# A change to a kernel

A Trainium2 kernel in Tile for eight cores. Each change is traced through the code before it is run; then its result is given, and at the end why.

## The inputs

From the reference program:

~~~python
D_MODEL = 1024
BATCH = 1
SEQ = 256
DEPTH = 2
GRID_W = 64
CTX_LEN = 256
RET_HEADS = 4
RET_QK_HEAD = 128
RET_V_HEAD = 256
RET_QK_WIDTH = RET_HEADS * RET_QK_HEAD
RET_V_WIDTH = RET_HEADS * RET_V_HEAD
CONV_WIDTH = 1024
CONV_TAPS = 3
D_FF = 2816
CHUNK = 128
N_MOD = 9
ROPE_BASE = 10000.0
NORM_EPS = 1e-6
IN_SECTIONS = (RET_QK_WIDTH, RET_V_WIDTH, RET_QK_WIDTH, RET_V_WIDTH, CONV_WIDTH, CONV_WIDTH, CONV_WIDTH, D_MODEL, D_MODEL)
IN_WIDTH = 2 * RET_QK_WIDTH + 2 * RET_V_WIDTH + 3 * CONV_WIDTH + 2 * D_MODEL
KV_WIDTH = RET_QK_WIDTH + RET_V_WIDTH
kernel_name = "hybrid_retention_shortconv_macaron_dit"
_drawn_inputs = setup_float32
def setup_float32(seed: int = 0) -> dict:
    key = jax.random.key(0)
    ks = jax.random.split(key, 20)
    def nrm(k, shape, scale=1.0):
        return jax.random.normal(k, shape, jnp.float32) * scale
    base_decay = jnp.log1p(-jnp.power(2.0, -5.0 - jnp.arange(RET_HEADS, dtype=jnp.float32)))
    return {
        "x": nrm(ks[0], (BATCH, SEQ, D_MODEL)),
        "c": nrm(ks[1], (BATCH, D_MODEL)),
        "ctx": nrm(ks[2], (BATCH, CTX_LEN, D_MODEL)),
        "c_ctx": nrm(ks[3], (D_MODEL,)),
        "norm_w": 1.0 + nrm(ks[4], (DEPTH, 3, D_MODEL), 0.05),
        "w_mod": nrm(ks[5], (DEPTH, D_MODEL, N_MOD * D_MODEL), 0.3 * D_MODEL ** -0.5),
        "b_mod": nrm(ks[6], (DEPTH, N_MOD * D_MODEL), 0.02),
        "ffn1_w_up": nrm(ks[7], (DEPTH, D_MODEL, 2 * D_FF), D_MODEL ** -0.5),
        "ffn1_w_down": nrm(ks[8], (DEPTH, D_FF, D_MODEL), D_FF ** -0.5),
        "w_in": nrm(ks[9], (DEPTH, D_MODEL, IN_WIDTH), D_MODEL ** -0.5),
        "ret_log_decay": base_decay[None, None, :] * (1.0 + nrm(ks[10], (DEPTH, 2, RET_HEADS), 0.05)),
        "conv_w": nrm(ks[11], (DEPTH, CONV_TAPS, CONV_WIDTH), CONV_TAPS ** -0.5),
        "w_ret_out": nrm(ks[12], (DEPTH, RET_V_WIDTH, D_MODEL), RET_V_WIDTH ** -0.5),
        "w_conv_out": nrm(ks[13], (DEPTH, CONV_WIDTH, D_MODEL), CONV_WIDTH ** -0.5),
        "w_out": nrm(ks[14], (DEPTH, D_MODEL, D_MODEL), D_MODEL ** -0.5),
        "ffn2_w_up": nrm(ks[15], (DEPTH, D_MODEL, 2 * D_FF), D_MODEL ** -0.5),
        "ffn2_w_down": nrm(ks[16], (DEPTH, D_FF, D_MODEL), D_FF ** -0.5),
        "final_norm_w": 1.0 + nrm(ks[17], (D_MODEL,), 0.05),
    }
def setup_float32(seed=0):
    import zlib
    import numpy as np
    out = dict(_drawn_inputs(seed))
    spreads = {}
    factors = {'c_ctx': 3.007, 'norm_w': 2.982}
    for name, (base, spread) in spreads.items():
        noise = np.random.default_rng([zlib.crc32(name.encode()), seed]).standard_normal(out[name].shape)
        drawn = base * np.exp(spread * noise) if base else spread * noise
        out[name] = __import__('jax').numpy.asarray(drawn.astype(out[name].dtype))
    for name, factor in factors.items():
        out[name] = (out[name] * factor).astype(out[name].dtype)
    return out
def setup_inputs():
    return {k: jnp.asarray(v).astype(jnp.bfloat16) for k, v in setup_float32(0).items()}
~~~

## The kernel

This version passes the check below. Lines that stand in the diff are not repeated here, as marked.

~~~python
import math
import numpy as np
import concourse.bass as bass
from concourse import mybir
from concourse.kernels.custom_comms import mesh
BF = mybir.dt.bfloat16
F32 = mybir.dt.float32
I32 = mybir.dt.int32
ACT = mybir.ActivationFunctionType
OP = mybir.AluOpType
G8 = [list(range(8))]
P, KT, T, TS = 128, 8, 256, 32
FF = 352
# ... lines 14 to 19 stand in the diff
    return {"x": (None, ax, None), "ctx": (None, ax, None)}
def rope_tables():
    n_freq = 32
    inv = (10000.0 ** (-np.arange(n_freq, dtype=np.float32) / n_freq)).astype(np.float32)
    tok = np.arange(256)
    cos = np.zeros((128, 256), np.float32)
    sin = np.zeros((128, 256), np.float32)
    for blk, pos in ((0, tok // 64), (64, tok % 64)):
        ang = pos[None, :].astype(np.float32) * inv[:, None]
        cos[blk:blk + 32] = np.cos(ang)
        cos[blk + 32:blk + 64] = np.cos(ang)
        sin[blk:blk + 32] = -np.sin(ang)
        sin[blk + 32:blk + 64] = np.sin(ang)
    return cos, sin
def rel_tables():
    j = np.arange(128)[:, None, None]
    rf = np.zeros((2, 128, 4, 128), np.float32)
    rb = np.zeros((2, 128, 4, 128), np.float32)
    mf = np.zeros((2, 128, 4, 128), np.float32)
    mb = np.zeros((2, 128, 4, 128), np.float32)
    for half in range(2):
        i = half * 128 + np.arange(128)[None, None, :]
        jt = np.arange(2)[None, :, None]
        key = jt * 128 + j
        rf[half, :, 0:2] = i + 256 - key
        rb[half, :, 0:2] = 256 - i + key
        mf[half, :, 0:2] = 1.0
        mb[half, :, 0:2] = 1.0
        rf[half, :, 2:4] = np.maximum(i - key, 0)
        rb[half, :, 2:4] = np.maximum(key - i, 0)
        mf[half, :, 2:4] = (i >= key)
        mb[half, :, 2:4] = (key >= i)
    return np.concatenate([rf, rb], 2).reshape(2, 128, 1024), np.concatenate([mf[:, :, 2:], mb[:, :, 2:]], 2).reshape(2, 128, 512)
def kernel(tc, ins, outs):
    nc = tc.nc
    out = outs[0]
    cos_np, sin_np = rope_tables()
    rel_np, msk_np = rel_tables()
    rot_np = np.stack([np.concatenate([cos_np, sin_np, cos_np[:, a:a + 128], sin_np[:, a:a + 128]], 1) for a in (0, 128)])
# ... lines 59 to 64 stand in the diff
    cst = np.concatenate([np.eye(128, dtype=np.float32), perm], 1).astype(ml_dtypes.bfloat16)
    cst_d = nc.inline_tensor(cst, name="cst_tab")
    import contextlib
    with contextlib.ExitStack() as es:
        wp = es.enter_context(tc.sbuf_pool(name="wp", bufs=1))
        cp = es.enter_context(tc.sbuf_pool(name="cp", bufs=1))
        ap = es.enter_context(tc.sbuf_pool(name="ap", bufs=2))
        pA = es.enter_context(tc.psum_pool(name="pA", bufs=5))
# ... lines 73 to 83 stand in the diff
        nc.vector.memset(warm[:], 0.0)
        cc = cp.tile([18, 128], BF, name="cc")
        ld(cc[0:8, :], ins["c"][0].rearrange("(k p) -> k p", p=128))
        ld(cc[8:16, :], ins["c_ctx"][:].rearrange("(k p) -> k p", p=128))
        bm = [ins["b_mod"][l].rearrange("(t p) -> t p", p=128) for l in range(2)]
        ld(cc[16:18, :], bm[0][bass.ds(sp_pid * 2, 2), :])
        cst_t = cp.tile([128, 256], BF, name="cst_t")
        nc.scalar.dma_start(out=cst_t[:], in_=cst_d[:, :])
        ident = cst_t[:, 0:128]
        permt = cst_t[:, 128:256]
        xin = {}
        for s, nm in (("x", "x"), ("c", "ctx")):
# ... lines 96 to 106 stand in the diff
        wm0 = ins["w_mod"][0].rearrange("(k p) m -> p k m", p=128)
        wm1 = ins["w_mod"][1].rearrange("(k p) m -> p k m", p=128)
        for k in range(0, 8, 4):
            ld(wmA[:, k:k + 4], wm0[:, k:k + 4, bass.ds(sp_pid * 256, 256)])
        st = cp.tile([78, 128], BF, name="st")
        ld(st[0:48, :], ins["norm_w"].rearrange("l i (k p) -> (l i k) p", p=128))
        ld(st[48:56, :], ins["final_norm_w"].rearrange("(k p) -> k p", p=128))
# ... lines 114 to 160 stand in the diff
                ld(wo[:, a:a + 512], ins["w_out"][l][bass.ds(sp_pid * 128, 128), a:a + 512])
# ... lines 162 to 176 stand in the diff
            clk["t"] += max(n, 64) / 1950.0
# ... lines 178 to 183 stand in the diff
            return s + str(turn[s])
        ones = cp.tile([128, 128], BF, name="ones")
# ... lines 186 to 191 stand in the diff
        nc.scalar.activation(cT[:], pt[:, 0:16].rearrange("p (c k) -> p k c", c=2), ACT.Silu)
        vecA = cp.tile([128, 2], F32, name="vecA")
        nc.vector.tensor_copy(vecA[:], pt[:, 16:18])
        xr = {}
        for s in ("x", "c"):
            px = pB.tile([128, 8, 32], BF, name="px", tag="pb")
            for k in range(8):
                nc.tensor.transpose(px[:, k, :], xin[s][:, k * 128:(k + 1) * 128], cst_t[0:32, 0:32])
            xr[s] = cp.tile([128, 8, 32], F32, name="xr_" + s)
            nc.vector.tensor_copy(xr[s][:], px[:])
        def mods(wt, n, bias, name):
            ps = pB.tile([128, n, 2], F32, name="psmod", tag="pm", bufs=1)
            for t in range(n):
                for k in range(8):
                    mm(ps[:, t, :], wt[:, k, t * 128:(t + 1) * 128], cT[:, k, :], k == 0, k == 7, 2)
                if t % 3 == 2:
                    yield 0.0
            sd = cp.tile([128, n * 2], F32, name="sd_" + name)
            nc.vector.tensor_tensor(sd[:].rearrange("p (t c) -> p t c", c=2), ps[:], bias.unsqueeze(2).to_broadcast([128, n, 2]), OP.add)
            rv = cp.tile([128, 8, n * 2], F32, name="rv_" + name)
            mesh.tile_mesh_allgather_device(tc, rv[:], sd[:], "R p f -> S p R f", replica_groups=G8, stream="m")
            MV[name] = rv[:].rearrange("p r (t c) -> p (r t) c", c=2)
        MV = {}
        AB = {}
        def derive(l, i, s, mv, base):
            ci = 0 if s == "x" else 1
            sh = mv[:, base:base + 8, ci]
            sc = mv[:, base + 8:base + 16, ci]
            A = cp.tile([128, 8], F32, name="A_%d%d%s" % (l, i, s))
            w = vec[:, (l * 3 + i) * 8:(l * 3 + i) * 8 + 8]
            nc.vector.scalar_tensor_tensor(A[:], sc, 1.0, w, OP.add, OP.mult)
            AB[l, i, s] = (A, sh)
        GT = {}
        def derive_gate(l, i, s, mv, base):
            ci = 0 if s == "x" else 1
            g = cp.tile([128, 8], F32, name="G_%d%d%s" % (l, i, s))
            nc.vector.tensor_scalar(g[:], mv[:, base:base + 8, ci], 0.5, None, OP.mult)
# ... lines 229 to 242 stand in the diff
            sq = ap.tile([128, 8, 32], BF, name="sq", tag="sq")
# ... lines 244 to 253 stand in the diff
            if B is None:
                nc.vector.tensor_tensor(send, xa[:], rb, OP.mult)
# ... lines 256 to 273 stand in the diff
            A, B = AB[0, 0, s]
            sd = ap.tile([128, 256], BF, name="ysend", tag="ysend")
            nc.vector.tensor_tensor(xa[:], xa[:], bc_f(A[:]), OP.mult)
            nc.vector.tensor_tensor(sd[:].rearrange("p (k t) -> p k t", k=8), xa[:], bc_f(B), OP.add)
            yb = ap.tile([128, 8, 256], BF, name="yb", tag="b4", bufs=8)
            mesh.tile_mesh_allgather_device(tc, yb[:], sd[:], "R p f -> S p R f", replica_groups=G8, stream=strm(s))
            Y[s] = yb[:].rearrange("p r (k t) -> p r k t", k=8)
        def masks():
            lg = cp.tile([128, 4], F32, name="lg")
            nc.vector.tensor_copy(lg[:], lgb[:])
            lns = cp.tile([128, 1], F32, name="lns")
            nc.vector.memset(lns[:], -0.5 * math.log(128.0))
            for l in range(2):
                e = [ap.tile([128, 512], F32, name="dexp%d" % d, tag="mg", bufs=2) for d in range(2)]
                for d in range(2):
                    nc.scalar.activation(e[d][:], rmt[:, d * 512:(d + 1) * 512], ACT.Exp, scale=lg[:, 2 * l + d:2 * l + d + 1], bias=lns[:])
                    nc.vector.tensor_tensor(e[d][:, 256:512], e[d][:, 256:512], rmt[:, 1024 + d * 256:1280 + d * 256], OP.mult)
                dm = cp.tile([128, 512], F32, name="DM%d" % l)
                nc.vector.tensor_tensor(dm[:], e[0][:], e[1][:], OP.add)
                DM.append(dm)
            nc.scalar.activation(warm[:], warm[:], ACT.Silu)
        def norm_gather(s, l, i):
            A, B = AB[l, i, s]
            sd = ap.tile([128, 256], BF, name="ysend", tag="ysend")
            yield from norm_send(s, A[:], B, sd[:].rearrange("p (k t) -> p k t", k=8))
            yb = ap.tile([128, 8, 256], BF, name="yb", tag="b4", bufs=8)
            mesh.tile_mesh_allgather_device(tc, yb[:], sd[:], "R p f -> S p R f", replica_groups=G8, stream=strm(s))
            Y[s] = yb[:].rearrange("p r (k t) -> p r k t", k=8)
            yield L_NORM
# ... lines 303 to 309 stand in the diff
            acc(ps[:], lambda r: ident, lambda r: ar[:, r, :], 256)
            psv = ps[:].rearrange("p (k t) -> p k t", k=8)
            if late_gate is not None:
                tmp = ap.tile([128, 8, 32], F32, name="tmpu", tag="e1", bufs=8)
                nc.vector.tensor_tensor(tmp[:], psv, bc_f(late_gate()), OP.mult)
                nc.vector.tensor_tensor(xr[s][:], xr[s][:], tmp[:], OP.add)
            else:
                nc.vector.tensor_tensor(xr[s][:], xr[s][:], psv, OP.add)
        def evac_rows(ds, q, ps, gate):
            dst = ds[:].rearrange("p s (m t) -> p s m t", t=32)
            src = ps[:].rearrange("p (m s t) -> p s m t", m=2, s=8)
            if gate is None:
                (nc.scalar.copy if q % 2 else nc.vector.tensor_copy)(dst[:, :, 2 * q:2 * q + 2, :], src)
                return
            m = 2 * q
            nc.vector.tensor_scalar(dst[:, :, m, :], src[:, :, 0, :], gate[:, m:m + 1], None, OP.mult)
            nc.scalar.activation(dst[:, :, m + 1, :], src[:, :, 1, :], ACT.Copy, scale=gate[:, m + 1:m + 2])
        def full(ps):
            return ps.rearrange("p (r t) -> p r t", r=8)
        def ffn(s, l, f):
            i = 0 if f == 1 else 2
            y = Y[s]
            wu, wd = W["u", l, f], W["d", l, f]
            hh = ap.tile([128, 3, 256], BF, name="hh", tag="hh")
            for m in range(3):
                z = KSZ[m]
                ps = pA.tile([128, 512], F32, name="psup", tag="pa")
                for ab in range(2):
                    acc(full(ps[0:z, ab * 256:(ab + 1) * 256]), lambda k: wu[:, ab, k, m * 128:m * 128 + z], lambda k: y[:, :, k, :], 256)
                sa = ap.tile([128, 256], F32, name="sa", tag="e1", bufs=8)
                nc.scalar.activation(sa[0:z], ps[0:z, 0:256], ACT.Silu)
                nc.vector.tensor_tensor(hh[0:z, m], sa[0:z], ps[0:z, 256:512], OP.mult)
                yield L_ACT if m == 2 else 0.0
            late = l == 0 and f == 1
            gate = None if late else GT[l, i, s]
            ds = ap.tile([128, 8, 256], BF, name="ds", tag="b4", bufs=8)
            for q in range(4):
                ps = pA.tile([128, 512], F32, name="psdn", tag="pa")
                for j in range(2):
# ... lines 349 to 355 stand in the diff
        def rope(dst, tb, cos, sin, n):
            pr = pB.tile([128, 256], F32, name="prope", tag="pb")
            mm(pr[:, 0:n], permt, tb, True, True, n)
            t1 = ap.tile([128, 256], F32, name="rt1", tag="e1", bufs=8)
            nc.vector.tensor_tensor(t1[:, 0:n], tb, cos, OP.mult)
            t2 = ap.tile([128, 256], F32, name="rt2", tag="e1", bufs=8)
            nc.vector.tensor_tensor(t2[:, 0:n], pr[:, 0:n], sin, OP.mult)
            nc.vector.tensor_tensor(dst, t1[:, 0:n], t2[:, 0:n], OP.add)
        def proj_k(s, l):
            wk = W["m", l][0]
            y = Y[s]
            ps = pA.tile([128, 512], F32, name="psk", tag="pa")
            acc(full(ps[:, 0:256]), lambda k: wk[:, k], lambda k: y[:, :, k, :], 256)
            kT = ap.tile([128, 256], BF, name="kT", tag="kT_" + s, bufs=1)
            if s == "x":
                kb = ap.tile([128, 256], BF, name="kb", tag="e1", bufs=8)
                nc.scalar.copy(kb[:], ps[:, 0:256])
                return kT, kb
            nc.scalar.copy(kT[:], ps[:, 0:256])
            return kT, None
        def proj_v(s, l):
            wv = W["m", l][1]
            y = Y[s]
            ps = pA.tile([128, 512], F32, name="psv", tag="pa")
            for dt in range(2):
                acc(full(ps[:, dt * 256:(dt + 1) * 256]), lambda k: wv[:, k, dt * 128:(dt + 1) * 128], lambda k: y[:, :, k, :], 256)
            vT = ap.tile([128, 2, 256], BF, name="vT", tag="e1", bufs=8)
            nc.scalar.copy(vT[:].rearrange("p a b -> p (a b)"), ps[:])
            return vT
        def flip_v(s, vT):
            vv = ap.tile([128, 2, 256], BF, name="vv", tag="vv_" + s, bufs=1)
            pv = pB.tile([128, 512], BF, name="pv", tag="pb")
            for tt in range(2):
                for dt in range(2):
                    nc.tensor.transpose(pv[:, tt * 256 + dt * 128:tt * 256 + (dt + 1) * 128], vT[:, dt, tt * 128:(tt + 1) * 128], ident)
                    clk["t"] += 0.07
            nc.scalar.copy(vv[:].rearrange("p a b -> p (a b)"), pv[:])
            return vv
        def ctx_kv(l):
            kT, _ = proj_k("c", l)
            vT = proj_v("c", l)
            yield L_ACT
            KV["c", l] = (kT, flip_v("c", vT))
            EV["kv", l] = clk["t"] + 1.0
        def mixer(s, l):
            y = Y[s]
            wk, wv, wq, wg, wc, wro, wco, wo = W["m", l]
            yh = ap.tile([128, 4, 8, 32], BF, name="yh", tag="yh", bufs=1)
# ... lines 404 to 409 stand in the diff
            acc(ps[:, 0:128].rearrange("p (r t) -> p r t", r=4), lambda k: wq[:, k], lambda k: yh[:, :, k, :], 128)
            qT = ap.tile([128, 128], BF, name="qT", tag="qT")
            if s == "x":
                rope(kT[:], kb[:], cos_k, sin_k, 256)
                qb = ap.tile([128, 128], BF, name="qb", tag="qb")
# ... lines 415 to 420 stand in the diff
                EV["kv", l] = clk["t"] + 1.0
            psc = pA.tile([128, 512], F32, name="psc", tag="pa")
            for j, c in enumerate((1, 2)):
                acc(full(psc[:, j * 256:(j + 1) * 256]), lambda k: wc[:, c, k], lambda k: y[:, :, k, :], 256)
            if s == "x":
                rope(qT[:], qb[:], cos_q, sin_q, 128)
            cs = ap.tile([128, 256], F32, name="cs", tag="e1", bufs=8)
            nc.scalar.copy(cs[:], psc[:, 0:256])
            u = ap.tile([128, 258], F32, name="u", tag="e1", bufs=8)
            nc.vector.memset(u[:, 0:1], 0.0)
            nc.vector.memset(u[:, 257:258], 0.0)
            nc.vector.tensor_tensor(u[:, 1:257], cs[:], psc[:, 256:512], OP.mult)
            cw = [vec[:, 56 + l * 3 + t:57 + l * 3 + t] for t in range(3)]
            cy = ap.tile([128, 256], F32, name="cy", tag="e1", bufs=8)
            nc.vector.tensor_scalar(cy[:], u[:, 0:256], cw[0], None, OP.mult)
            nc.vector.scalar_tensor_tensor(cy[:], u[:, 1:257], cw[1], cy[:], OP.mult, OP.add)
            nc.vector.scalar_tensor_tensor(cy[:], u[:, 2:258], cw[2], cy[:], OP.mult, OP.add)
            yield 0.0
            psb = pA.tile([128, 512], F32, name="psb", tag="pa")
            acc(full(psb[:, 0:256]), lambda k: wc[:, 0, k], lambda k: y[:, :, k, :], 256)
            csd = ap.tile([128, 256], BF, name="csd", tag="csd")
# ... lines 442 to 447 stand in the diff
            sg = ap.tile([128, 256], F32, name="sg", tag="e1", bufs=8)
            nc.scalar.activation(sg[:], psg[:, 0:256], ACT.Silu)
            yield 0.0
            if s == "x":
                yield ("ev", ("kv", l))
            keys = ([("c", 0, 0), ("c", 1, 1)] if s == "x" else []) + [(s, 0, 2), (s, 1, 3)]
            j0 = keys[0][2]
            pss = pA.tile([128, 512], F32, name="pss", tag="pa")
            for (ks, jt, slot) in keys:
# ... lines 457 to 464 stand in the diff
                    mm(pso[:, dt * 128:(dt + 1) * 128], KV[ks, l][1][:, jt, dt * 128:(dt + 1) * 128], pT[:, slot * 128:(slot + 1) * 128], n == 0, n == len(keys) - 1, 128)
            osq = ap.tile([128, 256], BF, name="osq", tag="osq")
            nc.scalar.activation(osq[:], pso[:, 0:256], ACT.Square)
            og = ap.tile([128, 256], F32, name="og", tag="e1", bufs=8)
            nc.vector.tensor_tensor(og[:], pso[:, 0:256], sg[:], OP.mult)
# ... lines 470 to 476 stand in the diff
            nc.vector.tensor_tensor(osd[:].rearrange("p (d t) -> p d t", d=2), og[:].rearrange("p (d t) -> p d t", d=2), ro[:].unsqueeze(1).to_broadcast([128, 2, 128]), OP.mult)
            oa = ap.tile([128, 8, 256], BF, name="oa", tag="b4", bufs=8)
            mesh.tile_mesh_allgather_device(tc, oa[:], osd[:], "R p f -> S p R f", replica_groups=G8, stream=strm(s))
            gt = ap.tile([128, 512], BF, name="gt", tag="gt_" + s, bufs=1)
            nc.scalar.activation(gt[:], pgt[:], ACT.Tanh, scale=0.5)
            t_o = clk["t"] + 5.0
            yield 0.0
            py = pA.tile([128, 512], F32, name="py", tag="pa")
            acc(py[:, 256:512], lambda k: wco[:, k], lambda k: cv[:, k, :], 256)
            yield max(0.0, t_o - clk["t"])
            oav = oa[:].rearrange("p (h a) (d t) -> p h d a t", a=2, d=2)
            acc(py[:, 0:256].rearrange("p (a t) -> p a t", a=2), lambda k: wro[:, k], lambda k: oav[:, k // 2, k % 2], 256)
            mg = ap.tile([128, 512], F32, name="mg", tag="mg", bufs=2)
            nc.vector.scalar_tensor_tensor(mg[:], gt[:], 1.0, py[:], OP.add, OP.mult)
            mb = ap.tile([128, 256], BF, name="mb", tag="mb")
            nc.vector.tensor_tensor(mb[:], mg[:, 0:256], mg[:, 256:512], OP.add)
            yield 1.4
            ds = ap.tile([128, 8, 256], BF, name="ds", tag="b4", bufs=8)
            for q in range(4):
                ps = pA.tile([128, 512], F32, name="pswo", tag="pa")
                for j in range(2):
                    mt = 2 * q + j
                    mm(ps[:, j * 256:(j + 1) * 256], wo[:, mt * 128:(mt + 1) * 128], mb[:], True, True, 256)
# ... lines 500 to 522 stand in the diff
                        e[0] = clk["t"] + v
# ... lines 524 to 534 stand in the diff
        nc.vector.tensor_copy(vec[:], pt2[:])
        for s in ("x", "c"):
            startup_send(s, xa0[s])
        masks()
        clk["t"] = 12.0
        def mods0():
            yield from mods(wmB, 7, vec[:, 62:69], "b")
            for s in ("x", "c"):
                derive_gate(0, 0, s, MV["b"], 0)
                derive(0, 1, s, MV["b"], 8)
                derive_gate(0, 1, s, MV["b"], 24)
                derive(0, 2, s, MV["b"], 32)
                derive_gate(0, 2, s, MV["b"], 48)
            EV["mod0"] = clk["t"] + 3.0
        def mods1():
            yield from mods(wm1t, 9, vec[:, 69:78], "c")
            for s in ("x", "c"):
                derive(1, 0, s, MV["c"], 0)
                derive(1, 1, s, MV["c"], 24)
                derive_gate(1, 0, s, MV["c"], 16)
            derive_gate(1, 1, "x", MV["c"], 40)
            derive(1, 2, "x", MV["c"], 48)
            derive_gate(1, 2, "x", MV["c"], 64)
            EV["mod1"] = clk["t"] + 3.0
        load_mix(0)
        load_up(0, 2)
        load_down(0, 2)
        wm1t = load_mod(wm1, 9, 0)
        load_up(1, 1)
        load_down(1, 1)
        load_mix(1)
        load_up(1, 2)
        load_down(1, 2)
        def stream(s):
            yield from ffn(s, 0, 1)
            yield from norm_gather(s, 0, 1)
            yield from mixer(s, 0)
            yield from norm_gather(s, 0, 2)
            yield from ffn(s, 0, 2)
            yield ("ev", "mod1")
            yield from norm_gather(s, 1, 0)
            yield from ffn(s, 1, 1)
            yield from norm_gather(s, 1, 1)
            if s == "c":
                yield from ctx_kv(1)
                return
            yield from mixer(s, 1)
            yield from norm_gather(s, 1, 2)
            yield from ffn(s, 1, 2)
        run([(16.0, mods0()), (12.0, stream("x")), (12.5, stream("c")), (55.0, mods1())])
        yf = ap.tile([128, 8, 32], BF, name="yfin", tag="yfin", bufs=1)
        for _ in norm_send("x", vec[:, 48:56], None, yf[:]):
            pass
        pf = pB.tile([32, 1024], BF, name="pfin", tag="pb")
        for k in range(8):
            nc.tensor.transpose(pf[:, k * 128:(k + 1) * 128], yf[:, k, :], ident)
        fs = ap.tile([32, 1024], BF, name="fs", tag="mg", bufs=2)
        nc.vector.tensor_copy(fs[:], pf[:])
# ... lines 593 to 596 stand in the diff
~~~

## The check

Each version is built for the chip and then run in the instruction-level simulator with its race detector on. The run must end, and the outputs must be finite and agree with the reference within bounds. A version can fail by a data race, a semaphore race, a deadlock, NaN or inf, wrong values, a read of memory that it has not written, or a refusal by the build. The simulator fills memory that was never written with NaN and refuses most reads of bytes that still belong to an earlier tile. Tile gives a tile its slot at its first write; tiles of one tag take their slots in the order in which the code first writes them, while other ready work may be reordered; a deadlock over slots is found when the kernel is built.

## Change 1, to the kernel above

~~~diff
--- before.py
+++ after.py
@@ -14,6 +14,7 @@
 EPS = 1e-6
 KSZ = (128, 128, 96)
 K4 = ((0, 2), (2, 4), (4, 6), (6, 8))
+K8 = tuple((k, k + 1) for k in range(8))
 K5 = ((0, 2), (2, 3), (3, 5), (5, 6), (6, 8))
 def input_shard_spec():
     ax = ("core_a", "core_b", "hbm")
@@ -59,6 +60,8 @@
     rot_d = nc.inline_tensor(rot_np, name="rot_tab")
     rel_d = nc.inline_tensor(np.concatenate([rel_np, msk_np], 2).astype(np.float16), name="rel_tab")
     import ml_dtypes
+    eps_hi = float(np.float32(EPS).astype(ml_dtypes.bfloat16))
+    eps_lo = float(np.float32(EPS - eps_hi).astype(ml_dtypes.bfloat16))
     perm = np.zeros((128, 128), np.float32)
     for p in range(128):
         perm[p ^ 32, p] = 1.0
@@ -73,11 +76,9 @@
         pB = es.enter_context(tc.psum_pool(name="pB", bufs=2))
         es.enter_context(tc.manual_schedule(engines={mybir.EngineType.PE, mybir.EngineType.DVE, mybir.EngineType.Activation}))
         sp_pid = nc.sync.partition_id()
-        ac_pid = nc.scalar.partition_id()
         dv_pid = nc.vector.partition_id()
         sp_h = nc.sync.snap(sp_pid // 2)
-        ac_h = nc.scalar.snap(ac_pid // 2)
-        ac_half = nc.scalar.snap(ac_pid % 2)
+        sp_half = nc.sync.snap(sp_pid % 2)
         def ld(dst, src):
             nc.sync.dma_start(out=dst, in_=src)
         warm = cp.tile([128, 8], F32, name="warm")
@@ -96,11 +97,6 @@
             xin[s] = ap.tile([32, 1024], BF, name="xin_" + s, tag="b4", bufs=8)
             nc.scalar.dma_start(out=xin[s][:], in_=ins[nm][0])
         nc.scalar.activation(warm[:], warm[:], ACT.Silu)
-        rmt = ap.tile([128, 1536], mybir.dt.float16, name="rmt", tag="b4", bufs=8)
-        nc.scalar.dma_start(out=rmt[:], in_=rel_d[bass.ds(ac_half, 1)].rearrange("a p f -> p (a f)"))
-        lgb = cp.tile([128, 4], BF, name="lgb")
-        lsrc = ins["ret_log_decay"].rearrange("l d h -> (l d) h")[:, bass.ds(ac_h, 1)]
-        nc.scalar.dma_start(out=lgb[:].unsqueeze(2), in_=lsrc.partition_broadcast(128))
         rot = cp.tile([128, 768], F32, name="rot")
         cos_k, sin_k, cos_q, sin_q = rot[:, 0:256], rot[:, 256:512], rot[:, 512:640], rot[:, 640:768]
         wmA = wp.tile([128, 8, 256], BF, name="wmA", tag="wd", bufs=2)
@@ -114,47 +110,51 @@
         ld(st[56:62, :], ins["conv_w"].rearrange("l t c -> (l t) c")[:, bass.ds(sp_pid * 128, 128)])
         ld(st[62:69, :], bm[0][bass.ds(sp_pid * 7 + 16, 7), :])
         ld(st[69:78, :], bm[1][bass.ds(sp_pid * 9, 9), :])
+        rmt = ap.tile([128, 1536], mybir.dt.float16, name="rmt", tag="b4", bufs=8)
+        lgb = cp.tile([128, 4], BF, name="lgb")
         W = {}
         def load_up(l, f):
             wu = wp.tile([128, 2, 8, FF], BF, name="wu", tag="wu", bufs=2)
             src = ins["ffn%d_w_up" % f][l].rearrange("(k p) m -> p k m", p=128)
-            for a, b in K5:
+            for a, b in (K5 if (l, f) == (0, 1) else K8):
                 for ab in range(2):
                     ld(wu[:, ab, a:b], src[:, a:b, bass.ds(sp_pid * FF + ab * 2816, FF)])
             W["u", l, f] = wu
         def load_down(l, f):
             wd = wp.tile([128, 3, 1024], BF, name="wd", tag="wd", bufs=2)
             src = ins["ffn%d_w_down" % f][l]
+            z = 512 if (l, f) == (0, 1) else 256
             for k in range(3):
-                for a in (0, 512):
-                    ld(wd[0:KSZ[k], k, a:a + 512], src[bass.ds(sp_pid * FF + k * 128, KSZ[k]), a:a + 512])
+                for a in range(0, 1024, z):
+                    ld(wd[0:KSZ[k], k, a:a + z], src[bass.ds(sp_pid * FF + k * 128, KSZ[k]), a:a + z])
             W["d", l, f] = wd
         def load_mix(l):
+            KM = K8 if l else K4
             src = ins["w_in"][l].rearrange("(k p) m -> p k m", p=128)
             wk = wp.tile([128, 8, 128], BF, name="wk", tag="wk", bufs=2)
             wv = wp.tile([128, 8, 256], BF, name="wv", tag="wv", bufs=2)
             wq = wp.tile([128, 8, 128], BF, name="wq", tag="wq", bufs=2)
             wg = wp.tile([128, 8, 256], BF, name="wg", tag="wg", bufs=2)
             wc = wp.tile([128, 5, 8, 128], BF, name="wc", tag="wc", bufs=2)
-            for a, b in K4:
+            for a, b in KM:
                 ld(wk[:, a:b], src[:, a:b, bass.ds(sp_h * 128, 128)])
-            for a, b in K4:
+            for a, b in KM:
                 ld(wq[:, a:b], src[:, a:b, bass.ds(sp_h * 128 + 1536, 128)])
-            for a, b in K4:
+            for a, b in KM:
                 ld(wv[:, a:b], src[:, a:b, bass.ds(sp_h * 256 + 512, 256)])
             for c in (1, 2, 0):
-                for a, b in K4:
+                for a, b in KM:
                     ld(wc[:, c, a:b], src[:, a:b, bass.ds(sp_pid * 128 + 3072 + c * 1024, 128)])
-            for a, b in K4:
+            for a, b in KM:
                 ld(wg[:, a:b], src[:, a:b, bass.ds(sp_h * 256 + 2048, 256)])
             for c in (3, 4):
-                for a, b in K4:
+                for a, b in KM:
                     ld(wc[:, c, a:b], src[:, a:b, bass.ds(sp_pid * 128 + 3072 + c * 1024, 128)])
             wro = wp.tile([128, 8, 128], BF, name="wro", tag="wro", bufs=2)
             wco = wp.tile([128, 8, 128], BF, name="wco", tag="wco", bufs=2)
             for t, n in ((wro, "w_ret_out"), (wco, "w_conv_out")):
                 s2 = ins[n][l].rearrange("(k p) m -> p k m", p=128)
-                for a, b in K4:
+                for a, b in KM:
                     ld(t[:, a:b], s2[:, a:b, bass.ds(sp_pid * 128, 128)])
             wo = wp.tile([128, 1024], BF, name="wo", tag="wo", bufs=2)
             for a in (0, 512):
@@ -162,15 +162,20 @@
             W["m", l] = (wk, wv, wq, wg, wc, wro, wco, wo)
         def load_mod(wsrc, n, base):
             w = wp.tile([128, 8, 1152], BF, name="wmB", tag="wmB", bufs=1)
-            h = n * 64
+            h = n * 128 // (2 if n == 7 else 3)
             for k in range(8):
-                for a in (0, h):
-                    ld(w[:, k, a:a + h], wsrc[:, k, bass.ds(sp_pid * (2 * h) + (base + a), h)])
+                for a in range(0, n * 128, h):
+                    ld(w[:, k, a:a + h], wsrc[:, k, bass.ds(sp_pid * (n * 128) + (base + a), h)])
             return w
         load_up(0, 1)
+        lsrc = ins["ret_log_decay"].rearrange("l d h -> (l d) h")[:, bass.ds(sp_h, 1)]
+        ld(lgb[:].unsqueeze(2), lsrc.partition_broadcast(128))
+        for a in range(3):
+            ld(rmt[:, a * 512:(a + 1) * 512], rel_d[bass.ds(sp_half, 1), :, a * 512:(a + 1) * 512].rearrange("a p f -> p (a f)"))
+        load_down(0, 1)
         wmB = load_mod(wm0, 7, 2048)
-        load_down(0, 1)
-        nc.scalar.dma_start(out=rot[:], in_=rot_d[bass.ds(ac_half, 1)].rearrange("a p f -> p (a f)"))
+        for a in range(3):
+            ld(rot[:, a * 256:(a + 1) * 256], rot_d[bass.ds(sp_half, 1), :, a * 256:(a + 1) * 256].rearrange("a p f -> p (a f)"))
         clk = {"t": 0.0}
         def mm(o, w, m, start, stop, n):
             nc.tensor.matmul(o, w, m, start=start, stop=stop)
@@ -178,6 +183,8 @@
         def acc(o, w, y, n, kk=8):
             for k in range(kk):
                 mm(o, w(k), y(k), k == 0, k == kk - 1, n)
+        wfill = cp.tile([128, 448], BF, name="wfill")
+        nc.vector.memset(wfill[:], 0.0)
         turn = {"x": 0, "c": 0}
         def strm(s):
             turn[s] ^= 1
@@ -186,6 +193,11 @@
         nc.vector.memset(ones[:], 1.0 / 1024.0)
         ones2 = cp.tile([128, 128], BF, name="ones2")
         nc.vector.memset(ones2[:], 1.0 / 256.0)
+        one2 = cp.tile([2, 128], BF, name="one2")
+        nc.vector.memset(one2[:], 1.0)
+        epsr = cp.tile([2, 128], BF, name="epsr")
+        nc.vector.memset(epsr[0:2, :], eps_lo)
+        nc.vector.memset(epsr[0:1, :], eps_hi)
         pt = pB.tile([128, 18], BF, name="pt", tag="pb")
         nc.tensor.transpose(pt[:], cc[:], cst_t[0:18, 0:18])
         cT = cp.tile([128, 8, 2], BF, name="cT")
@@ -229,14 +241,12 @@
             GT[l, i, s] = g
         def bc_f(a):
             return a.unsqueeze(2).to_broadcast([128, 8, 32])
-        def rsqrt(dst, src, n):
-            x = ap.tile([128, 128], F32, name="rqx", tag="rqx", bufs=1)
-            nc.vector.tensor_scalar(x[:, 0:n], src, EPS, None, OP.add)
-            y = ap.tile([128, 128], F32, name="rqy", tag="rqy", bufs=1)
-            nc.vector.tensor_scalar(y[:, 0:n].bitcast(I32), x[:, 0:n].bitcast(I32), -0.5, float(0x5F375A86), OP.mult, OP.add)
-            t = ap.tile([128, 128], F32, name="rqt", tag="rqt", bufs=1)
+        def rsqrt(dst, x, n):
+            y = ap.tile([128, 128], F32, name="rqy", tag="rqy", bufs=2)
+            nc.vector.tensor_scalar(y[:, 0:n].bitcast(I32), x.bitcast(I32), -0.5, float(0x5F375A86), OP.mult, OP.add)
+            t = ap.tile([128, 128], F32, name="rqt", tag="rqt", bufs=2)
             for it in range(2):
-                nc.vector.scalar_tensor_tensor(t[:, 0:n], x[:, 0:n], -0.5, y[:, 0:n], OP.mult, OP.mult)
+                nc.vector.scalar_tensor_tensor(t[:, 0:n], x, -0.5, y[:, 0:n], OP.mult, OP.mult)
                 nc.vector.tensor_tensor(t[:, 0:n], t[:, 0:n], y[:, 0:n], OP.mult)
                 nc.vector.scalar_tensor_tensor(dst if it == 1 else y[:, 0:n], t[:, 0:n], 1.5, y[:, 0:n], OP.add, OP.mult)
         def norm_send(s, A, B, send):
@@ -244,10 +254,11 @@
             nc.scalar.activation(sq[:], xr[s][:], ACT.Square)
             xa = ap.tile([128, 8, 32], F32, name="xa", tag="xa_" + s, bufs=1)
             nc.vector.tensor_tensor(xa[:], xr[s][:], bc_f(A), OP.mult)
-            yield L_SQ
+            yield U(L_SQ)
             ps = pB.tile([128, 32], F32, name="psn", tag="pb")
             for k in range(8):
-                mm(ps[:], ones[:], sq[:, k, :], k == 0, k == 7, 32)
+                mm(ps[:], ones[:], sq[:, k, :], k == 0, False, 32)
+            mm(ps[:], one2[:], epsr[:, 0:32], False, True, 32)
             rs = ap.tile([128, 32], F32, name="rs", tag="rs")
             rsqrt(rs[:], ps[:], 32)
             rb = rs[:].unsqueeze(1).to_broadcast([128, 8, 32])
@@ -256,18 +267,24 @@
             else:
                 nc.vector.tensor_tensor(xa[:], xa[:], rb, OP.mult)
                 nc.vector.tensor_tensor(send, xa[:], bc_f(B), OP.add)
+        class U(float):
+            pass
         L_SQ, L_NORM, L_A2A, L_ACT = 1.3, 5.6, 3.8, 1.1
         Y = {}
-        def startup_norm(s):
-            sq = ap.tile([128, 8, 32], BF, name="sq", tag="sq")
-            nc.scalar.activation(sq[:], xr[s][:], ACT.Square)
-            ps = pB.tile([128, 32], F32, name="psn", tag="pb")
-            for k in range(8):
-                mm(ps[:], ones[:], sq[:, k, :], k == 0, k == 7, 32)
-            rs = ap.tile([128, 32], F32, name="rs", tag="rs")
-            rsqrt(rs[:], ps[:], 32)
-            xa = ap.tile([128, 8, 32], F32, name="xa", tag="xa_" + s, bufs=1)
-            nc.vector.tensor_tensor(xa[:], xr[s][:], rs[:].unsqueeze(1).to_broadcast([128, 8, 32]), OP.mult)
+        def startup_norm():
+            ps = pB.tile([128, 64], F32, name="psn", tag="pb")
+            for j, s in enumerate(("x", "c")):
+                sq = ap.tile([128, 8, 32], BF, name="sq", tag="sq")
+                nc.scalar.activation(sq[:], xr[s][:], ACT.Square)
+                for k in range(8):
+                    mm(ps[:, j * 32:(j + 1) * 32], ones[:], sq[:, k, :], k == 0, False, 32)
+                mm(ps[:, j * 32:(j + 1) * 32], one2[:], epsr[:, 0:32], False, True, 32)
+            rs = ap.tile([128, 64], F32, name="rs2", tag="rs2", bufs=1)
+            rsqrt(rs[:], ps[:], 64)
+            xa = {}
+            for j, s in enumerate(("x", "c")):
+                xa[s] = ap.tile([128, 8, 32], F32, name="xa", tag="xa_" + s, bufs=1)
+                nc.vector.tensor_tensor(xa[s][:], xr[s][:], rs[:, j * 32:(j + 1) * 32].unsqueeze(1).to_broadcast([128, 8, 32]), OP.mult)
             return xa
         def startup_send(s, xa):
             derive(0, 0, s, MV["a"], 0)
@@ -303,7 +320,7 @@
         def reduce_update(s, ds, late_gate):
             ar = ap.tile([128, 8, 256], BF, name="ar", tag="b4", bufs=8)
             mesh.tile_mesh_alltoall_device(tc, ar[:], ds[:], replica_groups=G8, stream=strm(s))
-            yield L_A2A
+            yield U(L_A2A)
             if late_gate is not None:
                 yield ("ev", "mod0")
             ps = pB.tile([128, 256], F32, name="pssum", tag="pb")
@@ -349,7 +366,7 @@
                     mt = 2 * q + j
                     acc(ps[:, j * 256:(j + 1) * 256], lambda k: wd[0:KSZ[k], k, mt * 128:(mt + 1) * 128], lambda k: hh[0:KSZ[k], k], 256, kk=3)
                 evac_rows(ds, q, ps, gate)
-                if q == 1:
+                if q < 3:
                     yield 0.0
             yield from reduce_update(s, ds, (lambda: GT[l, i, s][:]) if late else None)
         KV = {}
@@ -404,6 +421,7 @@
             yf = y.rearrange("p r k t -> p r (k t)")
             nc.vector.tensor_copy(yh[:].rearrange("p r k t -> p r (k t)"), yf[:, bass.ds((dv_pid % 2) * 4, 4), :])
             kT, kb = proj_k(s, l)
+            yield 0.0
             vT = proj_v(s, l)
             yield 0.0
             ps = pA.tile([128, 512], F32, name="psq", tag="pa")
@@ -415,6 +433,7 @@
                 nc.scalar.copy(qb[:], ps[:, 0:128])
             else:
                 nc.scalar.copy(qT[:], ps[:, 0:128])
+            yield 0.0
             vv = flip_v(s, vT)
             KV[s, l] = (kT, vv)
             if s == "c":
@@ -442,6 +461,7 @@
             nc.vector.tensor_tensor(csd[:], cy[:], psb[:, 0:256], OP.mult)
             cv = ap.tile([128, 8, 256], BF, name="cv", tag="b4", bufs=8)
             mesh.tile_mesh_allgather_device(tc, cv[:], csd[:], "R p f -> S p R f", replica_groups=G8, stream=strm(s))
+            yield 0.0
             psg = pA.tile([128, 512], F32, name="psg", tag="pa")
             for dt in range(2):
                 acc(psg[:, dt * 128:(dt + 1) * 128].rearrange("p (r t) -> p r t", r=4), lambda k: wg[:, k, dt * 128:(dt + 1) * 128], lambda k: yh[:, :, k, :], 128)
@@ -457,8 +477,10 @@
                 mm(pss[:, slot * 128:(slot + 1) * 128], KV[ks, l][0][:, jt * 128:(jt + 1) * 128], qT[:], True, True, 128)
             pT = ap.tile([128, 512], BF, name="pT", tag="pT")
             nc.vector.tensor_tensor(pT[:, j0 * 128:], pss[:, j0 * 128:], DM[l][:, j0 * 128:], OP.mult)
+            yield 0.0
             pgt = pA.tile([128, 512], F32, name="pgt", tag="pa")
             acc(full(pgt[:, 0:256]), lambda k: wc[:, 3, k], lambda k: y[:, :, k, :], 256)
+            yield 0.0
             pso = pA.tile([128, 512], F32, name="pso", tag="pa")
             for dt in range(2):
                 for n, (ks, jt, slot) in enumerate(keys):
@@ -470,7 +492,8 @@
             acc(full(pgt[:, 256:512]), lambda k: wc[:, 4, k], lambda k: y[:, :, k, :], 256)
             psn = pB.tile([128, 128], F32, name="psn2", tag="pb")
             for dt in range(2):
-                mm(psn[:], ones2[:], osq[:, dt * 128:(dt + 1) * 128], dt == 0, dt == 1, 128)
+                mm(psn[:], ones2[:], osq[:, dt * 128:(dt + 1) * 128], dt == 0, False, 128)
+            mm(psn[:], one2[:], epsr[:], False, True, 128)
             ro = ap.tile([128, 128], F32, name="ro", tag="ro")
             rsqrt(ro[:], psn[:], 128)
             osd = ap.tile([128, 256], BF, name="osd", tag="osd")
@@ -500,23 +523,33 @@
                 evac_rows(ds, q, ps, GT[l, 1, s])
             yield from reduce_update(s, ds, None)
         EV = {}
+        pd = pB.tile([128, 448], F32, name="pd", tag="pm2", bufs=1)
+        def idle(gap):
+            for _ in range(int((gap - 0.5) / 0.5)):
+                nc.tensor.matmul(pd[:, 0:448], ident, wfill[:, 0:448], start=True, stop=True)
         def run(gens):
-            live = [[r, g, None] for r, g in gens]
+            live = [[r, g, None, False] for r, g in gens]
             while live:
                 best = None
-                for e in live:
+                for n, e in enumerate(live):
                     r = e[0]
                     if e[2] is not None:
                         if e[2] not in EV:
                             continue
                         r = max(r, EV[e[2]])
-                    if best is None or max(r, clk["t"]) < best[0] - 1e-9:
-                        best = (max(r, clk["t"]), e)
+                    key = (max(r, clk["t"] + 0.15), not e[3], n)
+                    if best is None or key < best[0]:
+                        best = (key, e, r)
                 assert best is not None, "emission stuck"
-                clk["t"], e = best
+                _, e, r = best
+                if r > clk["t"]:
+                    if r - clk["t"] > 1.2:
+                        idle(r - clk["t"])
+                    clk["t"] = r
                 e[2] = None
                 try:
                     v = next(e[1])
+                    e[3] = isinstance(v, U)
                     if isinstance(v, tuple):
                         e[2], e[0] = v[1], clk["t"]
                     else:
@@ -524,11 +557,9 @@
                 except StopIteration:
                     live.remove(e)
         DM = []
-        xa0 = {}
         for _ in mods(wmA, 2, vecA[:], "a"):
             pass
-        for s in ("x", "c"):
-            xa0[s] = startup_norm(s)
+        xa0 = startup_norm()
         pt2 = pB.tile([128, 78], BF, name="pt2", tag="pb")
         nc.tensor.transpose(pt2[:], st[:], cst_t[0:78, 0:78])
         vec = cp.tile([128, 78], F32, name="vec")
@@ -593,4 +624,3 @@
         fa = wp.tile([32, 8, 1024], BF, name="fa", tag="wmB", bufs=1)
         mesh.tile_mesh_allgather_device(tc, fa[:], fs[:], "R p f -> S p R f", replica_groups=G8, stream=strm("x"))
         nc.sync.dma_start(out=out[0].rearrange("(r p) f -> p r f", p=32), in_=fa[:])
-        print("emission clock", clk["t"])
~~~

### Trace

1. Hunks in order.
 - Constants: `K8`, `eps_hi`, `eps_lo`.
 - Core ids: the ACT snaps go and `sp_half` comes.
 - `rmt`, `lgb` and `rot` move to the sync queue; `rmt` keeps tag `b4`.
 - `load_up`, `load_down` and `load_mix` split finer; `load_mod` has a new piece size; `load_down(0, 1)` moves before `wmB`.
 - New SBUF tiles: `wfill`, `one2`, `epsr`.
 - `rsqrt` reads PSUM directly; `rqx` goes, and `rqy`/`rqt` get two slots.
 - Epsilon becomes a K=2 matmul in `psn` and `psn2`.
 - `startup_norm` joins both streams in one `[128, 64]` bank tile, with new tag `rs2`.
 - `U` marks two yields; more yields are added in `ffn` and `mixer`.
 - New PSUM tile `pd`, tag `pm2`; `idle`; new choice in `run`; the print is removed.

2. Moved loads. `rmt` is read as columns 0:1024 and 1024:1536 in `masks`. The three writes cover 0:512, 512:1024 and 1024:1536, all 1536 columns. `rot` gets 0:256, 256:512 and 512:768, which covers `cos_k`, `sin_k`, `cos_q` and `sin_q`. `lgb` is written whole before `lg` copies it. `sp_half` is `sp_pid % 2` as `ac_half` was, and `sp_h` equals the old `ac_h`. The waits that vanish with the ACT DMAs are replaced by tile dependencies on the sync DMAs. Every byte has a writer before its reader.

3. Split weights. `K8` gives (0,1) to (7,8), all eight k. `load_down` with z=256 takes a=0, 256, 512, 768 and ends at 1024. `load_mod(wm0, 7, 2048)`: h=896//2=448, a=0, 448, core stride 896, equal to the old 2*448. `load_mod(wm1, 9, 0)`: h=1152//3=384, a=0, 384, 768, stride 1152. `wd` slots: `wmA`, then (0,1); swapping `load_down` with `wmB` crosses different tags. Same bytes, smaller DMAs.

4. Epsilon matmul. `epsr[0:2]` is set to `eps_lo`, then row 0 to `eps_hi`; `one2` is ones on both rows. K=2 adds hi+lo, about 1e-6, to each output. Eight terms have `start` only at k=0, and the ninth has start False, stop True, so it accumulates. The operands both start at partition 0 and agree in K. In `psn2` the two dt terms are followed by N=128, matching `epsr[:]`. The value replaces the removed `OP.add` of `EPS`.

5. `rsqrt` from PSUM. The integer bitcast reads 4-byte words, and the Trainium skill's PSUM page allows VectorE reads of any dtype but only one PSUM tensor input. `scalar_tensor_tensor(t, x, -0.5, y)` has x in PSUM and y in SBUF; the later steps are SBUF only. Shapes passed are 32, 64 and 128 columns, each equal to n. The outputs go to SBUF.

6. `startup_norm`. Does the second group's `start` spoil the first? The x group at columns 0:32 is complete before c begins at 32:64. Clearing bits leaves data, so x keeps its sum, and no later x matmul exists. `rsqrt` reads 64 columns, and slices j*32 feed each stream. `sq` has two slots by the pool default.

7. Added yields and slots. `pgt` is held over one new yield per stream, so two streams hold at most two of five `pa` slots. `kb` and `vT` may both be held: two for x, one for c, and `rope` adds two, within the eight `e1` slots. `sg` crosses the pT and pgt yields and is released by `og`. `b4` holds per stream y and cv, then cv and oa, then ds and ar; this fits eight after `rmt` is read. `psn`, `prope` and `pv` are used up between yields, so two `pb` slots do not cross. `kT_c` waits on x's layer-0 reads as in the event order. No held set closes a cycle.

8. `run`. First trip: clk 12.0, x key 12.15, c 12.5, mods0 16, so x goes, with r equal to clk and no idle. A middle trip with a gap of 3.0 issues int(2.5/0.5)=5 fillers. The last trip removes the final generator. Keys are (float, bool, int), always comparable. `U` is defined before any generator runs, and `EV` names are unchanged. `idle` reads `ident` and `wfill`, both written before; `pd` is never read.

9. PSUM space for `pd`. Whole-bank slots would be pa 5 + pb 2 + pm 1 + pm2 1 = 9, above the eight banks. By bytes: 14336 for pa and pb, `psmod` at most 9*2*4=72, `pd` 448*4=1792, total 16200, under 16384. Is each slot rounded up to a bank? The stated padding says so, which would stop the build. The width 448 rather than 512 leaves 256 bytes, room enough for `psmod`, so the size reads as fitted to the remaining bank. If they share it, filler and `psmod` groups do not interleave: `mods` yields only after whole t groups, so a clear of bits hurts nothing. DVE's read into `sd` against a filler would then need same-bank ordering; no printed line shows it. This place remains the chief doubt.

10. SBUF. Growth is wfill 896, one2 256, epsr 256, rs2 256 and rq* net +512, about 2.1 KiB. The printed tiles add up to about 192 KiB, well below 208 KiB.

11. Weighing. Loads, arithmetic, emission and slots close. The riskiest access is the new `pd` tile: counted by whole banks it is a refusal, counted by bytes it fits with 184 to spare, and its odd width points to the latter. The forecast leans narrowly to a pass, with the build's space check as the first alternative and a bank conflict between `pd` and `psmod` second.

Verdict before the run: it passes the check (chance of passing: 56 in 100).

### Result

The version was refused by the build.

~~~text
ValueError: Not enough space for pool "pB" with 8 kb per partition, max_allocated=0 in MemoryType.PSUM. There was 3 banks left
Pool allocated at kernel.py:86
~~~

## Trying a fix

Step 9 found this fault: whole-bank slots give pa 5, pb 2, pm 1 and pm2 1, nine in all. The message is the same count. Pool `pB` wants 8 kb, four 2 KiB banks, while `pA` leaves 3. The set-off is `pd` with its own tag `pm2`. A repair must free that fourth bank; a `pb` tile per `idle` call does so.

~~~diff
--- before.py
+++ after.py
@@ -524,6 +524,6 @@
             yield from reduce_update(s, ds, None)
         EV = {}
-        pd = pB.tile([128, 448], F32, name="pd", tag="pm2", bufs=1)
         def idle(gap):
+            pd = pB.tile([128, 448], F32, name="pd", tag="pb")
             for _ in range(int((gap - 0.5) / 0.5)):
                 nc.tensor.matmul(pd[:, 0:448], ident, wfill[:, 0:448], start=True, stop=True)
~~~

Pool `pB` now has two `pb` banks and one `pm` bank, exactly the 3 left. `idle` runs only between generator steps, where no printed `pb` tile is still awaiting a later step, so a filler waits only for readers already emitted and closes no cycle. `psmod` keeps its own bank. The remaining risk is a second fault that the space error hid, in the new yields, the epsilon matmul or left-out lines. Chance of passing: 84 in 100.

The patched version passed the check.

The pass confirms that `pB` fits its three banks and that `pd` under tag `pb` deadlocks nowhere in this check; the patched version was not run on a chip. The patch cures the fault. The fillers and the rest of the change stay. What it gives up is the filler's own bank: a filler may now wait for readers of an earlier `pb` tile, and a later `pb` tile for the fillers.

## Why change 1 failed

The rule is the stated padding: each PSUM tile is padded to whole banks, here one bank each, and each tag has `bufs` slots of its own, so in this kernel, where no tile is placed with `offset=`, two tags never share a bank. Before the change, 5 for `pa`, 2 for `pb` and 1 for `pm` made exactly eight; the pools fitted with no bank to spare, and any new tag had to exceed them.

On a chip. The build refuses this version, so no program exists and nothing reaches a chip.

The trace in hindsight. Step 9 went wrong in its weighing. It had the count of nine banks and the padding rule, then set them aside for a sum in bytes (16200) and read the width 448 as fitted to the remaining bank. Two separate tags in one pool have separate slots, and no printed line lets them share a bank. All the `bufs` are printed, so the ninth bank could be counted before the run. Step 11 then ranked a near-certain refusal as an alternative to a pass.

The worry over `pd` and `psmod` in one bank belongs to no layout of this version, nor to the patched version, where `psmod` keeps its own bank under tag `pm`.

Step 7 says that the `pb` tiles do not cross yields, and names `psn`, `prope` and `pv` without `pssum` and `psn2`. In the printed lines those two are also read out before the next yield. The patched version rests on this claim, since its fillers take `pb` slots between generator steps, and its pass agrees with it.

To carry over. When a change adds a PSUM tag, raises its `bufs` or widens its largest tile, and no tile is placed with `offset=`, multiply each tag's `bufs` by the whole 2 KiB banks that its largest tile needs, sum over all tags of the PSUM pools open together, and compare with eight; the tile's byte width does not let it share a bank with another tag.
